# A change to a kernel

A Trainium2 kernel in Tile. Each change is traced through the code before it is run; then its result is given, and at the end why.

## The inputs

From the reference program:

~~~python
D_MODEL = 1024
BATCH = 1
SEQ = 1024
DEPTH = 1
DEC_BATCH = 1
DEC_SEQ = 64
PAST_LEN = 256
CHUNK = 64
Q_BLOCK = 128
HEAD_DIM = 64
FOX_HEADS = 4
DIFF_HEADS = 4
DIFF_DK = 32
DIFF_DV = 64
SB_HEADS = 4
GDN_HEADS = 4
GDN_DK = 64
GDN_DV = 64
CONV_WIDTH = 4
GDN_CHUNK = CHUNK
N_BRANCH = 4
BRANCH_W = 256
D_FF = -(-(8 * D_MODEL) // (3 * 256)) * 256
EPS = 1e-6
GDN_CONV_CH = GDN_HEADS * (2 * GDN_DK + GDN_DV)
FOX_COLS = 3 * FOX_HEADS * HEAD_DIM + FOX_HEADS
DIFF_COLS = 2 * DIFF_HEADS * 2 * DIFF_DK + DIFF_HEADS * DIFF_DV
SB_COLS = 3 * SB_HEADS * HEAD_DIM
GDN_COLS = GDN_CONV_CH + 2 * GDN_HEADS + GDN_HEADS * GDN_DV
GATE_COLS = N_BRANCH * D_MODEL
N_IN = FOX_COLS + DIFF_COLS + SB_COLS + GDN_COLS + GATE_COLS
SPLITS = (FOX_COLS, FOX_COLS + DIFF_COLS, FOX_COLS + DIFF_COLS + SB_COLS, FOX_COLS + DIFF_COLS + SB_COLS + GDN_COLS)
F32 = jnp.float32
kernel_name = 'hybrid_streaming_encoder_step'
_first_inputs = setup_inputs
_narrow_inputs = setup_inputs
~~~

The reference program's inputs, by name, type and shape:

~~~text
x_prompt: float32 [1, 1024, 1024]
x_sample: float32 [1, 64, 1024]
cache_fox_k: float32 [1, 1, 256, 4, 64]
cache_fox_v: float32 [1, 1, 256, 4, 64]
cache_fox_logf: float32 [1, 1, 256, 4]
cache_diff_k: float32 [1, 1, 256, 4, 64]
cache_diff_v: float32 [1, 1, 256, 4, 64]
cache_sb_k: float32 [1, 1, 256, 4, 64]
cache_sb_v: float32 [1, 1, 256, 4, 64]
state_gdn: float32 [1, 1, 4, 64, 64]
state_gdn_conv: float32 [1, 1, 3, 768]
norm1_g: float32 [1, 1024]
w_in: float32 [1, 1024, 7436]
b_fox_f: float32 [1, 4]
diff_lq1: float32 [1, 32]
diff_lk1: float32 [1, 32]
diff_lq2: float32 [1, 32]
diff_lk2: float32 [1, 32]
diff_subln_g: float32 [1, 64]
gdn_conv_w: float32 [1, 4, 768]
gdn_a_log: float32 [1, 4]
gdn_dt_bias: float32 [1, 4]
gdn_norm_g: float32 [1, 64]
w_branch: float32 [1, 4, 256, 1024]
w_out: float32 [1, 1024, 1024]
norm2_g: float32 [1, 1024]
w_ffn_gate: float32 [1, 1024, 2816]
w_ffn_up: float32 [1, 1024, 2816]
w_ffn_down: float32 [1, 2816, 1024]
final_norm_g: float32 [1024]
~~~

## The kernel

This version passes the check below. Parts that the changes do not touch are left out, as marked.

~~~python
import math
from contextlib import ExitStack
import concourse.bass as bass
import concourse.tile as tile
from concourse import mybir
from concourse.masks import make_identity
from concourse._compat import with_exitstack
F16 = mybir.dt.float16
BF16 = mybir.dt.bfloat16
F32 = mybir.dt.float32
AF = mybir.ActivationFunctionType
ALU = mybir.AluOpType
AX = mybir.AxisListType
PSUM = bass.MemoryType.PSUM
P = 128
D = 1024
KD = D // P
SEQ, SMP, PAST = 1024, 64, 256
T = SEQ + SMP
NT = 9
NH = 4
BW = 256
DFF = 2816
KF = DFF // P
EPS = 1e-6
OFF_FOX, OFF_DIFF, OFF_SB, OFF_GDN, OFF_GATE = 0, 772, 1540, 2308, 3340
OFF_ABZ = OFF_GDN + 768
PIECES = [(0, 364), (364, 364), (728, 360)]
WS = 32.0
IWS = 1.0 / WS
PS = 1024.0
IPS = 1.0 / PS
BIG = 1e30
LAM_INIT = 0.8 - 0.6 * math.exp(0.0)
HT = T // 2
GROUPS = (2, 4, 4, 4, 4, 4)
HSLOT = 6
PAIRED = (8, 0, 4, 1, 5, 2, 6, 3, 7)
QORD = (7, 6, 5, 4, 3, 2, 8, 1, 0)
FILL_SB, FILL_FOX, FILL_DIFF, FILL_GDN = 0.0143, 0.006, 0.0155, 8
def rows(t):
    return P if t < 8 else SMP
@with_exitstack
def tile_hybrid_encoder(ctx, tc, i, o):
    nc = tc.nc
    act, vec, gps, pe, sync = nc.scalar, nc.vector, nc.gpsimd, nc.tensor, nc.sync
    def acopy(out, in_, scale=1.0):
        return act.activation(out, in_, AF.Copy, scale=scale)
    def stt(out, in0, s, in1, op0, op1):
        return vec.scalar_tensor_tensor(out=out, in0=in0, scalar=s, in1=in1, op0=op0, op1=op1)
    def tt(out, in0, in1, op, eng=None):
        return (eng or vec).tensor_tensor(out=out, in0=in0, in1=in1, op=op)
    def ts(out, in0, s1, s2, op0, op1=None, eng=None):
        if op1 is None:
            return (eng or vec).tensor_scalar(out=out, in0=in0, scalar1=s1, scalar2=None, op0=op0)
        return (eng or vec).tensor_scalar(out=out, in0=in0, scalar1=s1, scalar2=s2, op0=op0, op1=op1)
    def bc(ap, shape):
        return ap.to_broadcast(shape)
    cp = ctx.enter_context(tc.tile_pool(name="const", bufs=1))
    gs_ = ExitStack()
    gs = gs_.enter_context(tc.tile_pool(name="gs", bufs=1, side="right"))
    up = ctx.enter_context(tc.tile_pool(name="u", bufs=1))
    wp = ctx.enter_context(tc.tile_pool(name="w", bufs=2, reuse_waits="tile"))
    pp_ = ExitStack()
    pp = pp_.enter_context(tc.tile_pool(name="ps", bufs=1, space=PSUM))
    def pd(name="pd"):
        return pp.tile([P, 512], F32, tag="d", name=name, bufs=2)
    def psc(name="psc"):
        return pp.tile([P, 512], F32, tag="s", name=name, bufs=3)
    def pso(name="pso"):
        return pp.tile([P, 512], F32, tag="o", name=name, bufs=1)
    def pgd(name="pgd"):
        return pp.tile([P, 512], F32, tag="g", name=name, bufs=2)
    ident = gs.tile([P, P], F32, name="ident")
    make_identity(nc, ident)
    identb = gs.tile([P, P], BF16, name="identb")
    vec.tensor_copy(identb, ident)
    mh = cp.tile([P, 1], F32, name="mh")
    vec.memset(mh, -0.5)
    mhb = gs.tile([P, 64], F32, name="mhb")
    vec.memset(mhb, -0.5)
    def afsel(t, cols, cm, base, op, fill):
        gps.affine_select(out=t, in_=t, compare_op=op, fill=fill, base=base, pattern=cols, channel_multiplier=cm)
    mk_fox = gs.tile([P, P], BF16, name="mk_fox")
    mk_sb = gs.tile([P, P], BF16, name="mk_sb")
    mk_diff = gs.tile([P, P], BF16, name="mk_diff")
# ... lines 87 to 91 left out
    vec.memset(mk_diff[0:64, 64:128], -BIG)
    def load_unit(parts, n, kk=8):
        with tc.high_priority():
            return load_unit_(parts, n, kk, wt("wh"), wt("wl"))
# ... lines 96 to 98 left out
    def wt(tag):
        pool = wp
        if w3:
            nwt[tag] = nwt.get(tag, 0) + 1
            if nwt[tag] % 3 == 0:
                pool = w3[0]
        return pool.tile([P, 8 * BW], F16, tag=tag, name=tag, bufs=2 if pool is wp else 1)
    def load_unit_(parts, n, kk, wh, wl, w32t=None):
        wh, wl = (a.rearrange("p (k c) -> p k c", k=8) for a in (wh, wl))
        for k0 in range(0, kk, 4):
            kn = min(4, kk - k0)
            w32 = w32t() if w32t else wp.tile([P, 4, BW], F32, tag="w32", name="w32", bufs=3)
# ... lines 111 to 121 left out
    def gemm_b(ps, n, xh, xl, tok, wu, N, ks=None):
        wh, wl = wu
        K = wh.shape[1] if ks is None else ks
        for k in range(K):
            a = xh[:, k, tok:tok + n]
            b = xl[:, k, tok:tok + n]
            pe.matmul(ps[:n, :N], lhsT=a, rhs=wh[:, k, :N], start=(k == 0), stop=False)
            pe.matmul(ps[:n, :N], lhsT=a, rhs=wl[:, k, :N], start=False, stop=False)
            pe.matmul(ps[:n, :N], lhsT=b, rhs=wh[:, k, :N], start=False, stop=(k == K - 1))
    def gemm_2(ps, n, xh, xl, tok, wa, wb, N):
        for k in range(KD):
            for x, q in ((xh, 0), (xh, 1), (xl, 0)):
                for h, w in enumerate((wa, wb)):
                    pe.matmul(ps[h * n:h * n + n, :N], lhsT=x[:, k, tok:tok + n], rhs=w[q][:, k, :N],
                              start=(k == 0 and x is xh and q == 0), stop=(k == KD - 1 and x is xl))
    def gemm_a(ps, wu, m0, xh, xl, off, n, K):
        wh, wl = wu
        for k in range(K):
            a = wh[:, k, m0:m0 + P]
            b = wl[:, k, m0:m0 + P]
            pe.matmul(ps[:, :n], lhsT=a, rhs=xh[:, k, off:off + n], start=(k == 0), stop=False)
            pe.matmul(ps[:, :n], lhsT=a, rhs=xl[:, k, off:off + n], start=False, stop=False)
            mm = pe.matmul(ps[:, :n], lhsT=b, rhs=xh[:, k, off:off + n], start=False, stop=(k == K - 1))
        return mm
    def rms_to(pool, xt, n, g_bc, outh, outl, tok):
        u32 = pool.tile([P, D], F32, tag="nu", name="u32", bufs=2)
        ss = pool.tile([P, 1], F32, tag="nss", name="ss", bufs=3)
        act.activation(u32[:n], xt[:n], AF.Square, accum_out=ss[:n])
        rs = pool.tile([P, 1], F32, tag="nrs", name="rs", bufs=3)
# ... lines 151 to 163 left out
    def xrows(t):
        return xp[t * P:(t + 1) * P] if t < 8 else xs
# ... lines 166 to 169 left out
    sp = sp_.enter_context(tc.tile_pool(name="sp", bufs=1, side="right", reuse_waits="tile"))
    pj = pj_.enter_context(tc.tile_pool(name="pj", bufs=1, side="right", reuse_waits="tile"))
    wa = wa_.enter_context(tc.tile_pool(name="wa", bufs=1, side="right", reuse_waits="tile"))
    u1 = up.tile([P, 2, KD, T], F16, tag="u", name="u1")
    uh, ul = u1[:, 0], u1[:, 1]
    with tc.tile_pool(name="n1", bufs=1, reuse_waits="tile") as n1:
        g1 = n1.tile([P, D], F32, name="g1")
        xts = []
        with tc.high_priority():
            for t in range(NT):
                xt = n1.tile([P, D], F32, tag="xt", name="xt", bufs=6)
                early = sync.dma_start(xt[:rows(t)], xrows(t))
                xts.append(xt)
                if t == 0:
                    sync.dma_start(g1, i["norm1_g"][0].partition_broadcast(P))
                    wua = load_unit_([(w_in, 0, OFF_ABZ, 264), (w_in, 0, OFF_FOX + 768, 4)], 268, 8,
                                     *(wa.tile([P, 8 * 268], F16, name="wa" + q) for q in "hl"),
                                     lambda: wa.tile([P, 4, 268], F32, tag="wa32", name="wa32", bufs=2))
# ... lines 188 to 192 left out
    KW = SEQ + PAST + SMP
    kd_ = {b: tc.dram_tile([KW, 1024 if b == "diff" else 512], F16, name="kd_" + b) for b in ("sb", "fox", "diff")}
    vd = {b: tc.dram_tile([KW, 512], F16, name="vd_" + b) for b in ("sb", "fox", "diff")}
    od = {b: tc.dram_tile([2, P, 2, T], F16, name="od_" + b) for b in ("sb", "fox")}
    gtd = {b: tc.dram_tile([D, T], F32, name="gtd_" + b) for b in ("sb", "fox", "diff", "gdn")}
    for b in ("diff", "gdn"):
        od[b] = tc.dram_tile([T, 512], F16, name="od_" + b)
    abf = gs.tile([P, NT, 12], F32, name="abf")
    vec.memset(abf, 0.0)
    gsm = gs.tile([P, 8], F32, name="gsm")
# ... lines 203 to 206 left out
    nega = gs.tile([P, 4], F32, name="nega")
    with tc.issue_after(early.ins):
        sync.dma_start(nega, i["gdn_a_log"][0].partition_broadcast(P))
    gnb = gs.tile([P, 64], F32, name="gnb")
# ... lines 211 to 213 left out
    wu = wua
    for t in range(NT):
        n = rows(t)
        ps = pd()
# ... lines 218 to 220 left out
        vec.tensor_scalar(out=abf[:n, t, 0:8], in0=ps[:n, 0:8], scalar1=IWS, scalar2=None, op0=ALU.mult)
        vec.tensor_scalar(out=abf[:n, t, 8:12], in0=ps[:n, 264:268], scalar1=IWS, scalar2=None, op0=ALU.mult)
        zt = pj.tile([P, BW], F32, tag="ev32", name="zt", bufs=4)
        acopy(zt[:n], ps[:n, 8:264], 0.5 * IWS)
        hp_.__exit__(None, None, None)
        zh = pj.tile([P, BW], F32, tag="ev32", name="zh", bufs=4)
# ... lines 227 to 232 left out
    fa = gs.tile([P, NT, 8], F32, name="fa")
    tt(fa[:, :, 0:4], abf[:, :, 8:12], bc(gsm[:, None, 0:4], [P, NT, 4]), ALU.add)
    tt(fa[:, :, 4:8], abf[:, :, 0:4], bc(gsm[:, None, 4:8], [P, NT, 4]), ALU.add)
    spl = gs.tile([P, NT, 8], F32, name="spl")
# ... lines 237 to 239 left out
    lf = gs.tile([P, NT + 2, 4], F32, name="lf")
    stt(lf[:, 0:NT], fa[:, :, 0:4], 0.0, spl[:, :, 0:4], ALU.min, ALU.subtract)
    gg = gs.tile([P, NT, 4], F32, name="gg")
# ... lines 243 to 245 left out
    beta = gs.tile([P, NT, 4], F32, name="beta")
# ... lines 247 to 254 left out
    cmp_ = cm_.enter_context(tc.tile_pool(name="cm", bufs=1, side="right", reuse_waits="tile"))
    cc_ = cmp_.tile([NH, 2, SEQ + PAST + SMP], F32, name="cc_")
    cT, cS = cc_[:, 0], cc_[:, 1]
    for t0, cols in (((0, 1, 2, 3), 0), ((4, 5, 6, 7), 512), ((9, 10, 8), 1024)):
        ps = psc("pct")
# ... lines 260 to 265 left out
    z4 = cmp_.tile([NH, SEQ], F32, name="z4")
    vec.memset(z4, 0.0)
    vec.tensor_tensor_scan(out=cS[:, 0:SEQ], data0=cT[:, 0:SEQ], data1=z4, initial=0.0, op0=ALU.add, op1=ALU.add)
    vec.tensor_tensor_scan(out=cS[:, SEQ:], data0=cT[:, SEQ:], data1=z4[:, 0:PAST + SMP], initial=0.0,
                           op0=ALU.add, op1=ALU.add)
# ... lines 271 to 275 left out
    def krow(t):
        return t * P if t < 8 else SEQ + PAST
    def put_k(b, src, s, n, row, r0=0):
        r = slice(r0, r0 + n)
        if b == "diff":
            ks = pj.tile([P, 8, 4, 32], F16, tag="ks", name="ks", bufs=4)
# ... lines 282 to 285 left out
        else:
            ks = pj.tile([P, NH, 2, 64], F16, tag="ks", name="ks", bufs=4)
# ... lines 288 to 291 left out
    def put_v(b, src, s, n, row, r0=0):
        r = slice(r0, r0 + n)
        vs = pj.tile([P, NH, 2, 64], F16, tag="vs", name="vs", bufs=4)
        s4 = src.rearrange("p (h e) -> p h e", h=NH)
        acopy(vs[r, :, 0, :], s4, s)
        stt(vs[r, :, 1, :], s4, s, vs[r, :, 0, :], ALU.mult, ALU.subtract)
        sync.dma_start(vd[b][row:row + n], vs[r].rearrange("p h l e -> p (h l e)"))
    def put_q(b, src, n, t):
        s = -IWS if b == "fox" else IWS
        if b == "diff":
            qs = pj.tile([P, 8, 2, 2, 32], F16, tag="qs", name="qs", bufs=5)
# ... lines 303 to 306 left out
        else:
            qs = pj.tile([P, NH, 2, 2, 64], F16, tag="qs", name="qs", bufs=5)
# ... lines 309 to 315 left out
    def proj_bank():
        nproj[0] += 1
        if not wide[0]:
            return pd()
        return (psc if nproj[0] % 2 else pd)()
    def project(b):
        off = br_off[b]
# ... lines 323 to 329 left out
        for which, name in zip((1, 2), br_out[b]):
            wu = load_unit([(w_in, 0, off + which * BW, BW)], BW)
            put = put_k if which == 1 else put_v
            for j in range(2):
                c32 = pj.tile([P, BW], F32, tag="ev32", name="c32", bufs=4)
                sync.dma_start(c32, i["cache_" + name][0, 0, j * P:(j + 1) * P].rearrange("p h e -> p (h e)"))
                put(b, c32, 1.0, P, SEQ + j * P)
            for t in (8, 0, 1, 2, 3, 4, 5, 6, 7):
# ... lines 338 to 346 left out
                with tc.high_priority():
                    if r0:
                        put_q(b, ps[:n, :BW], n, t)
                    e32 = pj.tile([P, BW], F32, tag="ev32", name="e32", bufs=4)
# ... lines 351 to 358 left out
    def qgeom(t):
        if t < 8:
            return P, 0, (t + 1) * P, [(j, P) for j in range(t + 1)]
        return SMP, SEQ, PAST + SMP, [(8, P), (9, P), (10, SMP)]
    def chunks(W):
        return [(c, min(512, W - c)) for c in range(0, W, 512)]
    def p_tiles(W, n):
        nb = (W + P - 1) // P
        st = at.tile([P, 2, 1024], F16, tag="st", name="st", bufs=3)
        sv = st.rearrange("p a b -> p (a b)")[:, :2 * nb * P].rearrange("p (a b) -> p a b", a=2)
        if W % P:
            vec.memset(sv[:n, :, W:], 0.0)
        pt = at.tile([P, 16, P], F16, tag="pt", name="pt", bufs=4)
        def transpose():
            sync.dma_start_transpose(out=pt[:, 0:2 * nb, 0:n], in_=sv[:n].rearrange("p a b -> p (a b)"))
            return lambda hl, j, ks: pt[:ks, hl * nb + j, 0:n]
        return sv, transpose
    def scores(ps, n, w, q0, q1, kk, col, mask, diag):
        two = q1 is not None
        last = mask is None and not two
        pe.matmul(ps[:n, :w], lhsT=q0, rhs=kk[:, col:col + w], start=True, stop=last)
        if mask is not None:
            pe.matmul(ps[:n, diag:diag + n], lhsT=identb[:n, :n], rhs=mask[:n, :n], start=False, stop=not two)
        if two:
            pe.matmul(ps[:n, :w], lhsT=q1, rhs=kk[:, col:col + w], start=False, stop=True)
    def pv_pair(b, pair, t, n, vt, vl, pts):
        ps = pso("pv")
        nb = len(vl)
        for j, (vi, ks) in enumerate(vl):
            for q, (vh, ph) in enumerate(((0, 0), (1, 0), (0, 1))):
                for hp in range(2):
                    pe.matmul(ps[64 * hp:64 * hp + 64, :n], lhsT=vt[:ks, vi, hp, vh, :],
                              rhs=pts[hp](ph, j, ks), start=(j == 0 and q == 0), stop=(j == nb - 1 and q == 2))
        os_ = at.tile([P, 2, P], F16, tag="os", name="os", bufs=2)
        acopy(os_[:, 0, :n], ps[:, :n], IPS)
        stt(os_[:, 1, :n], ps[:, :n], IPS, os_[:, 0, :n], ALU.mult, ALU.subtract)
        gps.dma_start(od[b][pair, :, :, t * P:t * P + n], os_[:, :, :n])
    def load_kv(b, pair):
        nk = 4 if b == "diff" else 2
        kT = []
        for q in range(0, nk, 2):
            k2 = at.tile([P, 2, KW], F16, tag="k", name="kT", bufs=3)
            sync.dma_start_transpose(out=k2, in_=kd_[b][:, (pair * nk + q) * P:(pair * nk + q + 2) * P])
            kT += [k2[:, 0], k2[:, 1]]
        vt = at.tile([P, 11, 2, 2, 64], F16, tag="v", name="vt", bufs=2)
# ... lines 404 to 408 left out
    def load_q(b, pair, t, n):
        qt = at.tile([P, 4, P], F16, tag="qt", name="qt", bufs=3)
        sync.dma_start_transpose(out=qt[:, :, 0:n], in_=qd[b][t * P:t * P + n, pair * 512:(pair + 1) * 512])
        return qt
    dense, side = [], []
    debt = [0.0]
    def drain(gens, last=None):
        while gens if last is None else last in gens:
            for _ in gens[0]:
                pass
            gens.pop(0)
    def fill(us):
        debt[0] += us
        debt[0] = min(debt[0], us + 4.0)
        while dense and debt[0] > 0:
            c = next(dense[0], None)
            if c is None:
                dense.pop(0)
            else:
                debt[0] -= c
        if side and next(side[0], None) is None:
            side.pop(0)
    def attend_sb():
        for pair in range(2):
            kT, vt = load_kv("sb", pair)
            for t in QORD:
# ... lines 435 to 437 left out
                for hp in range(2):
                    z = at.tile([P, 1024], F32, tag="wk", name="z", bufs=6)
                    e = at.tile([P, 1024], F32, tag="wk", name="e", bufs=6)
                    cu = at.tile([P, 1024], F32, tag="wk", name="cu", bufs=6)
# ... lines 442 to 462 left out
    def attend_fox():
        for pair in range(2):
            kT, vt = load_kv("fox", pair)
            ckb = cb.tile([P, 2, KW], F32, tag="ckb", name="ckb", bufs=1)
            for hp in range(2):
                gps.dma_start(ckb[:, hp], ckd[2 * pair + hp].partition_broadcast(P))
            for t in QORD:
                n, kc, W, vl = qgeom(t)
                qt = load_q("fox", pair, t, n)
                pts = []
                for hp in range(2):
                    s = at.tile([P, 1024], F32, tag="wk", name="s", bufs=6)
                    mn = at.tile([P, 4], F32, tag="sm", name="mn", bufs=6)
                    for c, (c0, w) in enumerate(chunks(W)):
                        ps = psc()
                        diag = W - n - c0 if c0 + w == W else None
                        scores(ps, n, w, qt[:, 2 * hp, :n], qt[:, 2 * hp + 1, :n], kT[hp], kc + c0,
                               mk_fox if diag is not None else None, diag)
                        vec.tensor_tensor_reduce(
                            out=s[:n, c0:c0 + w], in0=ps[:n, :w], in1=ckb[:n, hp, kc + c0:kc + c0 + w], scale=0.125,
                            scalar=(3e38 if c == 0 else mn[:n, c - 1:c]), op0=ALU.add, op1=ALU.min,
                            accum_out=mn[:n, c:c + 1])
                    act.activation(s[:n, :W], s[:n, :W], AF.Exp, scale=-1.0, bias=mn[:n, c:c + 1], accum_out=mn[:n, 2:3])
                    vec.reciprocal(mn[:n, 3:4], mn[:n, 2:3])
                    ts(mn[:n, 3:4], mn[:n, 3:4], PS, None, ALU.mult)
                    sv, tr = p_tiles(W, n)
                    acopy(sv[:n, 0, :W], s[:n, :W], mn[:n, 3:4])
                    stt(sv[:n, 1, :W], s[:n, :W], mn[:n, 3:4], sv[:n, 0, :W], ALU.mult, ALU.subtract)
                    pts.append(tr())
                fill(FILL_FOX * W)
                pv_pair("fox", pair, t, n, vt, vl, pts)
    lq = gs.tile([P, 4, 32], F32, name="lq")
# ... lines 495 to 498 left out
    lam = gs.tile([P, 2], F32, name="lam")
    vec.tensor_reduce(out=lam, in_=lq[:, 0:2], op=ALU.add, axis=AX.X)
    act.activation(lam, lam, AF.Exp)
    nlam = gs.tile([P, 1], F32, name="nlam")
    stt(nlam, lam[:, 1:2], -LAM_INIT, lam[:, 0:1], ALU.add, ALU.subtract)
    gsub = gs.tile([P, 64], F32, name="gsub")
# ... lines 505 to 507 left out
    SC = 32.0 ** -0.5
    def diff_out(pair, t, n, nb, vl, vt, hp, pt, o32):
# ... lines 510 to 515 left out
        t32 = at.tile([P, 64], F32, tag="t64", name="t32", bufs=2)
# ... lines 517 to 520 left out
        sq = at.tile([P, 2, 64], F32, tag="o32", name="sq", bufs=3)
        act.activation(sq[:n], o32[:n], AF.Square)
        ss = at.tile([P, 4], F32, tag="sm", name="ssd", bufs=6)
        vec.tensor_reduce(out=ss[:n, 0:2], in_=sq[:n], op=ALU.add, axis=AX.X)
# ... lines 525 to 528 left out
        os_ = at.tile([P, 2, 2, 64], F16, tag="osd", name="osd", bufs=2)
# ... lines 530 to 533 left out
    def attend_diff():
        for pair in range(2):
            kT, vt = load_kv("diff", pair)
            for t in QORD:
                n, kc, W, vl = qgeom(t)
                nb = len(vl)
                o32 = at.tile([P, 2, 64], F32, tag="o32", name="o32", bufs=3)
                qt = load_q("diff", pair, t, n)
                for hp in range(2):
                    sm = at.tile([P, 16], F32, tag="sm16", name="sm16", bufs=4)
                    pr = []
                    ch = chunks(W)
                    for c in range(2):
                        p = at.tile([P, 1024], F32, tag="wk", name="p", bufs=6)
                        pss = []
                        for cc, (c0, w) in enumerate(ch):
                            ps = psc()
                            m = mk_diff if (t < 8 and c0 + w == W) else None
                            scores(ps, n, w, qt[:, 2 * hp + c, :n], None, kT[2 * hp + c], kc + c0, m, W - n - c0)
                            vec.tensor_reduce(out=sm[:n, 2 * c + cc:2 * c + cc + 1], in_=ps[:n, :w], op=ALU.max, axis=AX.X)
                            pss.append(ps)
                        nm = sm[:n, 4 + c:5 + c]
                        if len(ch) == 2:
                            tt(nm, sm[:n, 2 * c:2 * c + 1], sm[:n, 2 * c + 1:2 * c + 2], ALU.max)
                            ts(nm, nm, -SC, None, ALU.mult)
                        else:
                            ts(nm, sm[:n, 2 * c:2 * c + 1], -SC, None, ALU.mult)
                        for cc, (c0, w) in enumerate(ch):
                            act.activation(p[:n, c0:c0 + w], pss[cc][:n, :w], AF.Exp, scale=SC, bias=nm,
                                           accum_out=sm[:n, 6 + 2 * c + cc:7 + 2 * c + cc])
                        if len(ch) == 2:
# ... lines 565 to 582 left out
    XG = 3 + SEQ + 3 + SMP
    def gdn_project(xg):
        for u2 in range(3):
            wu = load_unit([(w_in, 0, OFF_GDN + u2 * BW, BW)], BW)
            for m in range(2):
                for off, n in PIECES:
                    ps = pd()
                    gemm_a(ps, wu, m * P, uh, ul, off, n, KD)
                    np_ = min(n, SEQ - off)
                    with tc.high_priority():
                        acopy(xg[:, 2 * u2 + m, 3 + off:3 + off + np_], ps[:, :np_], IWS)
                        if np_ < n:
                            acopy(xg[:, 2 * u2 + m, XG - SMP:], ps[:, np_:n], IWS)
# ... lines 596 to 601 left out
    eg = gs.tile([P, 2, 36], F32, name="eg")
    last_tanh = [None]
    def gdn_pass1(g1p, xg):
        ubd = g1p.tile([P, P], F32, name="ubd")
# ... lines 606 to 608 left out
        half = g1p.tile([P, 2, P], F32, name="half")
# ... lines 610 to 613 left out
        ps = pgd("pgc")
# ... lines 615 to 617 left out
        gc = g1p.tile([P, 3, 36], F32, name="gc")
        vec.tensor_copy(gc.rearrange("p a b -> p (a b)"), ps[:, 0:108])
        act.activation(eg, gc[:, 1:3], AF.Exp)
        egc = g1p.tile([P, 36], F32, name="egc")
        act.activation(egc, gc[:, 0], AF.Exp)
        ekd = g1p.tile([P, 36], F32, name="ekd")
# ... lines 624 to 627 left out
        fac = g1p.tile([P, NT, 6, NH], F32, name="fac")
# ... lines 629 to 637 left out
        gcs = g1p.tile([36, P], F32, name="gcs")
# ... lines 639 to 641 left out
        dT = g1p.tile([P, 36, 64], F32, name="dT")
        for c in range(2):
            sync.dma_start(dT[64 * c:64 * c + 64], gcd[:, c].partition_broadcast(64))
        mge = g1p.tile([P, 64], F32, name="mge")
# ... lines 646 to 648 left out
        wc = g1p.tile([P, 6, 4], F32, name="wc")
# ... lines 650 to 653 left out
        def scores_of(t, n, gt, rec2):
# ... lines 655 to 663 left out
            a32 = g1p.tile([P, NH, 64], F32, tag="a32", name="a32", bufs=1)
            n32 = g1p.tile([P, NH, 64], F32, tag="n32", name="n32", bufs=2)
# ... lines 666 to 674 left out
        for grp in range(2):
            lo = 512 * grp
            width = 512 if grp == 0 else 512 + 3 + SMP
            sT = g1p.tile([P, 6, 579], F32, tag="sT", name="sT", bufs=1)
            for j in range(6):
# ... lines 680 to 687 left out
                th = g1p.tile([P, 579], F32, tag="th", name="th", bufs=1)
# ... lines 689 to 696 left out
            for t in (range(0, 4) if grp == 0 else range(4, 9)):
# ... lines 698 to 703 left out
                nat = g1p.tile([P, 8, 64], F32, tag="nat", name="nat", bufs=2)
                acopy(nat[:n].rearrange("p a e -> p (a e)"), pa[:n])
                sq = g1p.tile([P, 8, 64], F32, tag="sqg", name="sqg", bufs=1)
                act.activation(sq[:n].rearrange("p a e -> p (a e)"), pa[:n], AF.Square)
                rr = g1p.tile([P, 8], F32, tag="rr", name="rr", bufs=2)
# ... lines 709 to 711 left out
                ff = g1p.tile([P, 6, NH], F32, tag="ff", name="ff", bufs=2)
                tt(ff[:n, 0:2], fac[:n, t, 0:2], bc(rr[:n, None, 0:4], [n, 2, NH]), ALU.mult, eng=gps)
                tt(ff[:n, 2:6], fac[:n, t, 2:6], bc(rr[:n, None, 4:8], [n, 4, NH]), ALU.mult, eng=gps)
                tv = g1p.tile([P, 6, NH, 64], F32, tag="tv", name="tv", bufs=1)
# ... lines 716 to 718 left out
                stg = g1p.tile([P, 5, NH, 2, 64], F16, tag="stg", name="stg", bufs=1)
# ... lines 720 to 726 left out
                gt = g1p.tile([P, 4, NH, P], F16, tag="gt", name="gt", bufs=2)
                sync.dma_start_transpose(out=gt.rearrange("p v h t -> p (v h) t")[:, :, 0:n],
                                         in_=stg[:n, 1:5].rearrange("p v h l e -> p (v h l e)"))
                rec1 = g1p.tile([P, 1536], F16, tag="rec1", name="rec1", bufs=1)
                rec2 = g1p.tile([P, 1536], F16, tag="rec2", name="rec2", bufs=2)
# ... lines 732 to 736 left out
                vb = g1p.tile([P, NH, 64], F32, tag="vb", name="vb", bufs=1)
# ... lines 738 to 748 left out
    def gdn_solve():
        NP = 17 * NH
        with tc.tile_pool(name="gp2", bufs=1, side="right", reuse_waits="tile") as g2p:
            X = g2p.tile([NP, 2, 32, 32], F32, name="X")
            tmp = g2p.tile([NP, 512], F32, name="tmpx")
# ... lines 754 to 772 left out
    def new_state(S32, Sh, Sl):
        acopy(Sh, S32, 16.0)
        stt(Sl, S32, 16.0, Sh, ALU.mult, ALU.subtract)
    def gdn_seq(g3):
        ttbd = []
        for q in range(2):
            a = g3.tile([P, 2, NH, P], F16, name=f"ttbd{q}")
# ... lines 780 to 782 left out
        for q in range(2):
            a = g3.tile([P, NH, 64], F32, name=f"tt32{q}")
# ... lines 785 to 788 left out
        for q in range(2):
            a = g3.tile([P, 2, NH, 64], F16, name=f"vh{q}")
            vec.memset(a, 0.0)
            vhs.append(a)
        def fresh_state():
            return (g3.tile([P, NH, 64], F16, tag="Sh", name="Sh", bufs=2),
                    g3.tile([P, NH, 64], F16, tag="Sl", name="Sl", bufs=2))
        S32p = g3.tile([P, NH, 64], F32, name="S32p")
        S32s = g3.tile([P, NH, 64], F32, name="S32s")
# ... lines 798 to 800 left out
        for t in [8] + list(range(8)):
# ... lines 802 to 808 left out
            t11 = g3.tile([P, NH, 32], F32, tag="t11", name="t11", bufs=2)
            y21 = g3.tile([P, NH, 32], F32, tag="y21", name="y21", bufs=2)
# ... lines 811 to 833 left out
            rec1 = g3.tile([P, 1536], F16, tag="rec1", name="rec1b", bufs=1)
            rec2 = g3.tile([P, 1536], F16, tag="rec2", name="rec2b", bufs=2)
# ... lines 836 to 839 left out
            qe = g3.tile([P, NH, P], F16, tag="qe", name="qe", bufs=2)
# ... lines 841 to 853 left out
            u0 = g3.tile([P, NH, 64], F32, tag="u0", name="u0", bufs=2)
            acopy(u0[:n].rearrange("p h e -> p (h e)"), pu[:n, 0:256], 16.0)
            kc = g3.tile([P, NH, P], F16, tag="kc", name="kc", bufs=2)
# ... lines 857 to 859 left out
            zt = g3.tile([P, BW], F32, tag="zt", name="ztg", bufs=2)
# ... lines 861 to 863 left out
            for c in range(nch):
# ... lines 865 to 870 left out
                S1 = g3.tile([P, NH, 64], F32, tag="S1", name="S1", bufs=2)
                tt(S1, S32, bc(e4[:, :, None], [P, NH, 64]), ALU.mult)
                vn = g3.tile([P, NH, 64], F32, tag="vn", name="vn", bufs=2)
# ... lines 874 to 898 left out
            sq = g3.tile([P, NH, 64], F32, tag="sqo", name="sqo", bufs=1)
            pov = po[:n, 0:256].rearrange("p (h e) -> p h e", h=NH)
            act.activation(sq[:n], pov, AF.Square)
            ss = g3.tile([P, NH], F32, tag="sso", name="sso", bufs=2)
            vec.tensor_reduce(out=ss[:n], in_=sq[:n], op=ALU.add, axis=AX.X)
            ts(ss[:n], ss[:n], 2.0 ** -18 / 64, EPS, ALU.mult, ALU.add, eng=gps)
            tt(ss[:n], ss[:n], mhb[:n, 0:NH], ALU.pow, eng=gps)
            tt(z4g[:n], z4g[:n], bc(ss[:n, :, None], [n, NH, 64]), ALU.mult)
            tt(z4g[:n], z4g[:n], pov, ALU.mult)
            os_ = g3.tile([P, 2, BW], F16, tag="osg", name="osg", bufs=2)
            acopy(os_[:n, 0], zt[:n])
            tt(os_[:n, 1], zt[:n], os_[:n, 0], ALU.subtract)
            gps.dma_start(od["gdn"][t * P:t * P + n], os_[:n].rearrange("p l c -> p (l c)"))
    bidx = {"fox": 0, "diff": 1, "sb": 2, "gdn": 3}
    def spill_gates(b, sp):
        j = bidx[b]
        for d2 in range(4):
            wu = load_unit([(w_in, 0, OFF_GATE + j * D + d2 * BW, BW)], BW)
            for m in range(2):
                d = 2 * d2 + m
                for off, n in PIECES:
                    pg = pd("pgs")
                    gemm_a(pg, wu, m * P, uh, ul, off, n, KD)
                    th = sp.tile([P, 364], F32, tag="ths", name="ths", bufs=2)
                    with tc.high_priority():
                        acopy(th[:, :n], pg[:, :n], 0.5 * IWS)
                    gps.dma_start(gtd[b][d * P:(d + 1) * P, off:off + n], th[:, :n])
                    yield 3.7
    with tc.tile_pool(name="gp1", bufs=1, side="right", reuse_waits="tile") as g1p:
        xg = g1p.tile([P, 6, XG], F32, name="xg")
        vec.memset(xg[:, :, 0:3], 0.0)
        with tc.issue_after(early.ins):
            for j in range(6):
                sync.dma_start(xg[:, j, 3 + SEQ:6 + SEQ], i["state_gdn_conv"][0, 0][:, j * P:(j + 1) * P].rearrange("w p -> p w"))
# ... lines 933 to 941 left out
    at = ap_.enter_context(tc.tile_pool(name="at", bufs=1, reuse_waits="tile"))
# ... lines 943 to 945 left out
    with tc.issue_after(pre.ins):
        side.append(gdn_solve())
        attend_sb()
    drain(dense)
    drain(side)
    pj_.close()
    cb_ = ExitStack()
    cb = cb_.enter_context(tc.tile_pool(name="cb", bufs=1, side="right", reuse_waits="tile"))
    gd_ = ExitStack()
    g3 = gd_.enter_context(tc.tile_pool(name="gp3", bufs=1, side="right", reuse_waits="tile"))
    dense += [spill_gates(b, sp) for b in gtd]
    side.append(gdn_seq(g3))
    attend_fox()
    drain(side)
    gd_.close()
    cb_.close()
    br_ = ExitStack()
    brp = br_.enter_context(tc.tile_pool(name="br", bufs=1, side="right", reuse_waits="tile"))
    attend_diff()
    drain(dense)
    ap_.close()
    gp_ = ExitStack()
    mT = up.tile([P, 2, KD, T], F16, tag="u", name="mT")
    w3p = ctx.enter_context(tc.tile_pool(name="w3", bufs=1, reuse_waits="tile"))
    w3.append(w3p)
    w_out = i["w_out"][0]
    wus = []
    def load_out(c):
        if len(wus) < 3:
            slots = [wt("wh"), wt("wl")]
        else:
            slots = [w3p.tile([P, 8 * BW], F16, name="wo" + q) for q in "hl"]
        wus.append((c, load_unit_([(w_out, 0, c * BW, BW)], BW, 8, *slots)))
    gt_pool = gp_.enter_context(tc.tile_pool(name="gates", bufs=1, reuse_waits="tile"))
    wbr = i["w_branch"][0]
    pbk = (psc, pgd, psc, pgd, psc)
    nb_ = [0]
    mg = [(brp if d < 3 else gt_pool).tile([P, T], F32, tag=f"mg{d}", name=f"mg{d}") for d in range(KD)]
    order = ("sb", "fox", "diff", "gdn")
    for bi, b in enumerate(order):
        j = bidx[b]
        oT = brp.tile([P, 2, 2, T], F16, tag="oT", name="oT", bufs=2)
        if b in ("sb", "fox"):
            for pr in range(2):
                gps.dma_start(oT[:, :, pr], od[b][pr])
        else:
            sync.dma_start_transpose(out=oT.rearrange("p l r t -> p (l r) t"), in_=od[b])
        wbh = brp.tile([P, 2, D], F16, tag="wbh", name="wbh", bufs=2)
        wbl = brp.tile([P, 2, D], F16, tag="wbl", name="wbl", bufs=2)
        for k in range(2):
            w32 = wp.tile([P, 4, BW], F32, tag="w32", name="wb32", bufs=3)
            wv = w32.rearrange("p a b -> p (a b)")[:, :D]
            sync.dma_start(wv, wbr[j, k * P:(k + 1) * P])
            acopy(wbh[:, k], wv, WS)
            stt(wbl[:, k], wv, WS, wbh[:, k], ALU.mult, ALU.subtract)
        last = bi == len(order) - 1
        for c in {1: (1, 2), 2: (3, 0)}.get(bi, ()):
            load_out(c)
        for d, (off, n) in [(d, PIECES[p]) for p in (0, 2, 1) for d in range(KD)] if last else \
                [(d, p) for d in range(KD) for p in PIECES]:
            th = (brp if bi == 0 else gt_pool).tile([P, 364], F32, tag=("th0" if bi == 0 else "th"), name="thg",
                                                    bufs=(4 if bi == 0 else 12))
            sync.dma_start(th[:, :n], gtd[b][d * P:(d + 1) * P, off:off + n])
            act.activation(th[:, :n], th[:, :n], AF.Tanh)
            pt = pbk[nb_[0] % len(pbk)]("ptb")
            nb_[0] += 1
            last_ptb = gemm_a(pt, (wbh, wbl), d * P, oT[:, 0], oT[:, 1], off, n, 2)
            if bi == 0:
                stt(mg[d][:, off:off + n], th[:, :n], 1.0, pt[:, :n], ALU.add, ALU.mult)
            else:
                stt(th[:, :n], th[:, :n], 1.0, pt[:, :n], ALU.add, ALU.mult)
                tt(mg[d][:, off:off + n], mg[d][:, off:off + n], th[:, :n], ALU.add,
                   eng=vec if (d % 3 == 2 if last else off >= 728) else gps)
            if last:
                sl = slice(off, off + n)
                acopy(mT[:, 0, d, sl], mg[d][:, sl], 0.5 * IWS)
                stt(mT[:, 1, d, sl], mg[d][:, sl], 0.5 * IWS, mT[:, 0, d, sl], ALU.mult, ALU.subtract)
    gp_.close()
    br_.close()
    sp_.close()
    gs_.close()
    xp_ = ctx.enter_context(tc.tile_pool(name="X", bufs=1, reuse_waits="tile"))
    X = xp_.tile([P, 2, 28, HT], F16, name="X")
    op_ = ExitStack()
    opool = op_.enter_context(tc.tile_pool(name="op", bufs=1, reuse_waits="tile"))
    x2p = ctx.enter_context(tc.tile_pool(name="x2", bufs=1, side="right", reuse_waits="tile"))
    Sp = ctx.enter_context(tc.tile_pool(name="S", bufs=1, side="right", reuse_waits="tile"))
    x2a = x2p.tile([P, NT, D], F32, name="x2a")
    x2 = [x2a[:, t] for t in range(NT)]
    g2 = opool.tile([P, D], F32, tag="g2", name="g2")
# ... lines 1036 to 1039 left out
    HK = D // 2
    def norm_into(xt, n, u32, junk):
        ss = opool.tile([P, 1], F32, tag="nss", name="ss", bufs=3)
        act.activation(junk[:n], xt[:n], AF.Square, accum_out=ss[:n])
        rs = opool.tile([P, 1], F32, tag="nrs", name="rs", bufs=3)
        ts(rs[:n], ss[:n], 1.0 / D, EPS, ALU.mult, ALU.add, eng=gps)
        tt(rs[:n], rs[:n], mh[:n], ALU.pow, eng=gps)
        stt(u32[:n], xt[:n], rs[:n], g2[:n], ALU.mult, ALU.mult)
    xlo = [None]
    def norm_pair(xa, xb, n, col, last=False):
        ua = opool.tile([P, 2, HK], F32, tag="nu", name="ua", bufs=2)
        ub = opool.tile([P, 2, HK], F32, tag="nu", name="ub", bufs=2)
        T3_ = opool.tile([P, 3, HK], F32, tag="nT", name="nT", bufs=1)
# ... lines 1053 to 1063 left out
        for src, b0, nb in ((ua, 0, 2), (ub, 2, 2), (T3_, 4, 3)):
            if last and b0 == 2:
                yield
            sh = opool.tile([P, 3, HK], F16, tag="nst", name="nsh", bufs=4)
            sl = opool.tile([P, 3, HK], F16, tag="nst", name="nsl", bufs=4)
            acopy(sh[:n, :nb], src[:n])
            xlo[0] = tt(sl[:n, :nb], src[:n], sh[:n, :nb], ALU.subtract)
            for hl, st in ((0, sh), (1, sl)):
                sync.dma_start_transpose(out=X[:, hl, 4 * b0:4 * (b0 + nb), col:col + n],
                                         in_=st[:n, :nb].rearrange("p a b -> p (a b)"))
    pob = (pd, pgd, pd, pgd)
    def out_tile(t, c, wu):
        n = rows(t)
        ps = pob[nb_[0] % len(pob)]("pout")
        nb_[0] += 1
        with tc.issue_after(last_ptb.ins):
            gemm_b(ps, n, mT[:, 0], mT[:, 1], t * P, wu, BW)
        cs = slice(c * BW, (c + 1) * BW)
        stt(x2[t][:n, cs], ps[:n, :BW], IWS, x2[t][:n, cs], ALU.mult, ALU.add)
    def out_pair(t):
        if 4 <= t < 8:
            return norm_pair(x2[t - 4], x2[t], P, (t - 4) * P, t == PAIRED[-1])
        return norm_pair(x2[8], None, 32, 4 * P) if t == 8 else iter(())
    def out_sample():
        for (ca, wa_), (cb2, wb_) in (wus[0:2], wus[2:4]):
            ps = pob[nb_[0] % len(pob)]("pout")
            nb_[0] += 1
            with tc.issue_after(last_ptb.ins):
                gemm_2(ps, SMP, mT[:, 0], mT[:, 1], 8 * P, wa_, wb_, BW)
            for r, c in ((slice(0, SMP), ca), (slice(SMP, P), cb2)):
                cs = slice(c * BW, (c + 1) * BW)
                stt(x2[8][r, cs], ps[r, :BW], IWS, x2[8][r, cs], ALU.mult, ALU.add)
        up_ = opool.tile([P, 2, HK], F32, tag="nu", name="xup", bufs=2).rearrange("p a b -> p (a b)")
# ... lines 1097 to 1109 left out
    HS = 0.125
    FPC = ((0, 256, ((0, 256),)), (256, 288, ((0, 256), (256, 32))))
    with tc.tile_pool(name="ps2", bufs=1, space=PSUM) as pf:
        hbig = up.tile([P, HSLOT, 2, T], F16, tag="u", name="hT")
        def bank(tag):
            return pf.tile([P, 512], F32, tag=tag, name="p" + tag, bufs=2)
        def w32t(k, c):
            a = wp.tile([P, 4, BW], F32, tag="w32", name="w32f", bufs=3)
            return a.rearrange("p a b -> p (a b)")[:, :k * c].rearrange("p (k c) -> p k c", k=k)
        def ffn_weights(f):
            with tc.high_priority():
# ... lines 1121 to 1124 left out
                if f == 1:
                    wait_x = tc.issue_after(xlo[0].ins)
                    wait_x.__enter__()
                S = Sp.tile([P, 2, 4, P], F32, tag="S", name="S", bufs=1)
# ... lines 1129 to 1131 left out
                def split(h, l, src):
                    acopy(h, src, WS)
                    stt(l, src, WS, h, ALU.mult, ALU.subtract)
# ... lines 1135 to 1148 left out
        XB = {"B11": 0, "B21": 1, "T3": 2, "B22": 3, "T1": 4, "T2": 5, "T4": 6}
        def prod(ps, w, xb, c0, n, start, after=None):
            wh, wl = w
            b0 = 4 * XB[xb]
            with tc.issue_after(after) if after is not None else ExitStack():
                for k in range(4):
                    xh_, xl_ = X[:, 0, b0 + k, c0:c0 + n], X[:, 1, b0 + k, c0:c0 + n]
                    pe.matmul(ps[:, :n], lhsT=wh[:, k], rhs=xh_, start=(start and k == 0), stop=False, skip_group_check=not start)
                    pe.matmul(ps[:, :n], lhsT=wh[:, k], rhs=xl_, start=False, stop=False, skip_group_check=not start)
                    mm = pe.matmul(ps[:, :n], lhsT=wl[:, k], rhs=xh_, start=False, stop=(k == 3), skip_group_check=not start)
            return mm
        ft = None
        def ffn_block(f, piece_major=False):
# ... lines 1162 to 1165 left out
            def tmp(tag):
                if ft is not None:
                    return ft.tile([P, 288], F32, tag=tag, name=tag, bufs=2)
                if tag == "p1":
                    t0.append(opool.tile([P, 3, 256], F32, tag="nst", name="t0", bufs=4))
                return t0[0][:, ("p1", "U2", "p5").index(tag)]
            def tmp2(tag):
                if ft is not None:
                    return ft.tile([P, 2, 288], F32, tag=tag, name=tag, bufs=2)
                if tag == "s2":
                    t0.append(opool.tile([P, 2, 2, 256], F32, tag="g2", name="t2", bufs=1))
                return t0[1][:, ("s2", "c2").index(tag)]
# ... lines 1178 to 1228 left out
            if piece_major:
# ... lines 1230 to 1236 left out
                ft = ctx.enter_context(tc.tile_pool(name="ft", bufs=1, side="right", reuse_waits="tile"))
# ... lines 1238 to 1244 left out
        def down(f0, hts):
            K = len(hts)
# ... lines 1247 to 1267 left out
        fp = ctx.enter_context(tc.tile_pool(name="ff", bufs=1, reuse_waits="tile"))
        acc = {}
        gf = fp.tile([P, D], F32, name="gf")
# ... lines 1271 to 1281 left out
        xo = fp.tile([SMP, D], F32, name="xo")
        sync.dma_start(xo, x2[8][SMP:])
        tt(x2[8][:SMP], x2[8][:SMP], xo, ALU.add)
        for t in (8, 0, 1, 2, 3, 4, 5, 6, 7):
            n = rows(t)
            ss = fp.tile([P, 2], F32, tag="fss", name="fss", bufs=4)
            xh = [x2[t][:n, c * HK:(c + 1) * HK] for c in range(2)]
            dst = o["y_prompt"][0, t * P:(t + 1) * P] if t < 8 else o["y_sample"][0]
            for c in range(2):
                sq = fp.tile([P, HK], BF16, tag="fsq", name="fsq", bufs=2)
# ... lines 1292 to 1302 left out
_INS = ["x_prompt", "x_sample", "cache_fox_k", "cache_fox_v", "cache_fox_logf", "cache_diff_k", "cache_diff_v",
# ... lines 1304 to 1306 left out
def _state(pre, n):
    kv = (1, 1, n, 4, 64)
    return [(pre + "fox_k", kv), (pre + "fox_v", kv), (pre + "fox_logf", (1, 1, n, 4)), (pre + "diff_k", kv),
            (pre + "diff_v", kv), (pre + "sb_k", kv), (pre + "sb_v", kv), (pre + "gdn_state", (1, 1, 4, 64, 64)),
            (pre + "gdn_conv", (1, 1, 3, 768))]
_OUTS = [("y_prompt", (1, 1024, 1024)), ("y_sample", (1, 64, 1024))] + _state("p_", 1024) + _state("s_", 64)
def kernel(**inputs):
# ... lines 1314 to 1319 left out
    arrays, ins, outs = {}, {}, {}
    for name in _INS:
        a = _np.ascontiguousarray(inputs[name])
        arrays[f"in_{name}_dram"] = a
        ins[name] = nc.dram_tensor(f"in_{name}_dram", a.shape, _mybir.dt.from_np(a.dtype), kind="ExternalInput").ap()
    for name, shape in _OUTS:
        outs[name] = nc.dram_tensor(f"out_{name}_dram", shape, _mybir.dt.float32, kind="ExternalOutput").ap()
# ... lines 1327 to 1331 left out
~~~

## The check

Each version is built for the chip and then run in the instruction-level simulator with its race detector on. The run must end, and the outputs must be finite and agree with the reference within bounds. A version can fail by a data race, a semaphore race, a deadlock, NaN or inf, wrong values, a read of memory that it has not written, or a refusal by the build. The simulator fills memory that was never written with NaN and refuses most reads of bytes that still belong to an earlier tile. Tile gives a tile its slot at its first write; tiles of one tag take their slots in the order in which the code first writes them, while other ready work may be reordered; a deadlock over slots is found when the kernel is built. The race detector takes semaphore waits and drains, with what follows from them, as order. Queue order serves between TensorE's matmuls and transposes, except in the row-tile case below; on another engine it does not order a compute instruction's write after an earlier compute instruction's read, whatever the distance. It also counts as data races, when nothing orders them, two engines on one PSUM bank and 32-partition quadrant, reads included; two matmuls from different row tiles of one tiling mode into one bank and quadrant; and two Pool instructions in which different Q7 cores both read or both write the same 16 partitions, the cores being counted from each operand's start partition. A wait on an engine's compute instruction covers its earlier compute instructions. Most reads of SBUF or PSUM bytes last written under another tensor's name are refused, padding included.

## Change 1, to the kernel above

~~~diff
--- before.py
+++ after.py
@@ -376,11 +376,12 @@
     def scores(ps, n, w, q0, q1, kk, col, mask, diag):
         two = q1 is not None
         last = mask is None and not two
-        pe.matmul(ps[:n, :w], lhsT=q0, rhs=kk[:, col:col + w], start=True, stop=last)
+        mm = pe.matmul(ps[:n, :w], lhsT=q0, rhs=kk[:, col:col + w], start=True, stop=last)
         if mask is not None:
             pe.matmul(ps[:n, diag:diag + n], lhsT=identb[:n, :n], rhs=mask[:n, :n], start=False, stop=not two)
         if two:
             pe.matmul(ps[:n, :w], lhsT=q1, rhs=kk[:, col:col + w], start=False, stop=True)
+        return mm
     def pv_pair(b, pair, t, n, vt, vl, pts):
         ps = pso("pv")
         nb = len(vl)
@@ -549,7 +550,9 @@
                         for cc, (c0, w) in enumerate(ch):
                             ps = psc()
                             m = mk_diff if (t < 8 and c0 + w == W) else None
-                            scores(ps, n, w, qt[:, 2 * hp + c, :n], None, kT[2 * hp + c], kc + c0, m, W - n - c0)
+                            mm = scores(ps, n, w, qt[:, 2 * hp + c, :n], None, kT[2 * hp + c], kc + c0, m, W - n - c0)
+                            if pair == 1 and t == 3:
+                                gate_mark[0] = mm
                             vec.tensor_reduce(out=sm[:n, 2 * c + cc:2 * c + cc + 1], in_=ps[:n, :w], op=ALU.max, axis=AX.X)
                             pss.append(ps)
                         nm = sm[:n, 4 + c:5 + c]
@@ -910,6 +913,7 @@
             tt(os_[:n, 1], zt[:n], os_[:n, 0], ALU.subtract)
             gps.dma_start(od["gdn"][t * P:t * P + n], os_[:n].rearrange("p l c -> p (l c)"))
     bidx = {"fox": 0, "diff": 1, "sb": 2, "gdn": 3}
+    gate_mark = [None]
     def spill_gates(b, sp):
         j = bidx[b]
         for d2 in range(4):
@@ -918,7 +922,8 @@
                 d = 2 * d2 + m
                 for off, n in PIECES:
                     pg = pd("pgs")
-                    gemm_a(pg, wu, m * P, uh, ul, off, n, KD)
+                    with tc.issue_after(gate_mark[0].ins) if b == "gdn" else ExitStack():
+                        gemm_a(pg, wu, m * P, uh, ul, off, n, KD)
                     th = sp.tile([P, 364], F32, tag="ths", name="ths", bufs=2)
                     with tc.high_priority():
                         acopy(th[:, :n], pg[:, :n], 0.5 * IWS)
@@ -953,7 +958,7 @@
     cb = cb_.enter_context(tc.tile_pool(name="cb", bufs=1, side="right", reuse_waits="tile"))
     gd_ = ExitStack()
     g3 = gd_.enter_context(tc.tile_pool(name="gp3", bufs=1, side="right", reuse_waits="tile"))
-    dense += [spill_gates(b, sp) for b in gtd]
+    dense += [spill_gates(b, sp) for b in ("sb", "fox", "diff")]
     side.append(gdn_seq(g3))
     attend_fox()
     drain(side)
@@ -965,7 +970,6 @@
     drain(dense)
     ap_.close()
     gp_ = ExitStack()
-    mT = up.tile([P, 2, KD, T], F16, tag="u", name="mT")
     w3p = ctx.enter_context(tc.tile_pool(name="w3", bufs=1, reuse_waits="tile"))
     w3.append(w3p)
     w_out = i["w_out"][0]
@@ -982,8 +986,14 @@
     nb_ = [0]
     mg = [(brp if d < 3 else gt_pool).tile([P, T], F32, tag=f"mg{d}", name=f"mg{d}") for d in range(KD)]
     order = ("sb", "fox", "diff", "gdn")
+    late = spill_gates("gdn", sp)
+    ptb = []
     for bi, b in enumerate(order):
         j = bidx[b]
+        if bi == len(order) - 1:
+            for _ in late:
+                pass
+            mT = up.tile([P, 2, KD, T], F16, tag="u", name="mT")
         oT = brp.tile([P, 2, 2, T], F16, tag="oT", name="oT", bufs=2)
         if b in ("sb", "fox"):
             for pr in range(2):
@@ -999,7 +1009,7 @@
             acopy(wbh[:, k], wv, WS)
             stt(wbl[:, k], wv, WS, wbh[:, k], ALU.mult, ALU.subtract)
         last = bi == len(order) - 1
-        for c in {1: (1, 2), 2: (3, 0)}.get(bi, ()):
+        for c in {2: (1, 2), 3: (3, 0)}.get(bi, ()):
             load_out(c)
         for d, (off, n) in [(d, PIECES[p]) for p in (0, 2, 1) for d in range(KD)] if last else \
                 [(d, p) for d in range(KD) for p in PIECES]:
@@ -1009,13 +1019,15 @@
             act.activation(th[:, :n], th[:, :n], AF.Tanh)
             pt = pbk[nb_[0] % len(pbk)]("ptb")
             nb_[0] += 1
-            last_ptb = gemm_a(pt, (wbh, wbl), d * P, oT[:, 0], oT[:, 1], off, n, 2)
+            ptb.append(gemm_a(pt, (wbh, wbl), d * P, oT[:, 0], oT[:, 1], off, n, 2))
+            if len(ptb) % 3 == 0 and not last:
+                next(late, None)
             if bi == 0:
                 stt(mg[d][:, off:off + n], th[:, :n], 1.0, pt[:, :n], ALU.add, ALU.mult)
             else:
                 stt(th[:, :n], th[:, :n], 1.0, pt[:, :n], ALU.add, ALU.mult)
                 tt(mg[d][:, off:off + n], mg[d][:, off:off + n], th[:, :n], ALU.add,
-                   eng=vec if (d % 3 == 2 if last else off >= 728) else gps)
+                   eng=gps if last and d % 3 != 2 else vec)
             if last:
                 sl = slice(off, off + n)
                 acopy(mT[:, 0, d, sl], mg[d][:, sl], 0.5 * IWS)
@@ -1076,7 +1088,7 @@
         n = rows(t)
         ps = pob[nb_[0] % len(pob)]("pout")
         nb_[0] += 1
-        with tc.issue_after(last_ptb.ins):
+        with tc.issue_after(ptb[-1].ins):
             gemm_b(ps, n, mT[:, 0], mT[:, 1], t * P, wu, BW)
         cs = slice(c * BW, (c + 1) * BW)
         stt(x2[t][:n, cs], ps[:n, :BW], IWS, x2[t][:n, cs], ALU.mult, ALU.add)
@@ -1088,7 +1100,7 @@
         for (ca, wa_), (cb2, wb_) in (wus[0:2], wus[2:4]):
             ps = pob[nb_[0] % len(pob)]("pout")
             nb_[0] += 1
-            with tc.issue_after(last_ptb.ins):
+            with tc.issue_after(ptb[-1].ins):
                 gemm_2(ps, SMP, mT[:, 0], mT[:, 1], 8 * P, wa_, wb_, BW)
             for r, c in ((slice(0, SMP), ca), (slice(SMP, P), cb2)):
                 cs = slice(c * BW, (c + 1) * BW)
~~~

### Trace

1. Hunks in order.
 - `scores` returns its first matmul. No buffer changes.
 - `attend_diff` stores that matmul in `gate_mark[0]` when `pair == 1 and t == 3`.
 - `gate_mark = [None]` is added. In `spill_gates`, `gemm_a` for "gdn" is put under `tc.issue_after(gate_mark[0].ins)`: PSUM tag "d", tile `u1`, tags "wh"/"wl".
 - `dense` loses the "gdn" generator.
 - `mT` (pool `u`, tag "u", one slot) moves from before the branch loop to the start of its last trip.
 - `late = spill_gates("gdn", sp)` is advanced inside the branch loop; it touches tags "wh"/"wl"/"w32", "d" and "ths", and `gtd["gdn"]`.
 - The `load_out` trips move from bi 1 and 2 to bi 2 and 3.
 - `last_ptb` becomes the list `ptb`.
 - The `mg` additions change engine: VectorE everywhere except `last and d % 3 != 2`, which is gps.
 - `out_tile` and `out_sample` use `ptb[-1].ins`.

2. Is `gate_mark[0]` set before use? `attend_diff()` runs over both pairs and every t of QORD, 3 included. At t=3, W=512, so `chunks` gives one chunk; hp and c give four stores, and the last one stays. The closure finds `gate_mark`, defined before `attend_diff()` is called. `late` is first advanced in the branch loop, after that call. The edge points from a later matmul to an earlier one on the same engine, so it closes no cycle by itself.

3. Does `dense` still reach its end? It holds three generators, and `drain(dense)` after `attend_diff` empties it. The "gdn" one is not in it, so `gate_mark[0]` is never read as None.

4. How far does `late` get? It has 4 units × 2 m × 3 pieces = 24 yields. Each of bi 0, 1, 2 runs 8 × 3 = 24 `ptb` appends and calls `next` 8 times: 8, 16, 24. At bi 3, `for _ in late` finds only the end. Unit d2=0 is served by nexts 1–6, d2=1 by 7–12, d2=2 by 13–18, d2=3 by 19–24. All reads of `u1` are therefore written in the code before `mT` is made, and `mT` is first written in bi 3. The single "u" slot is freed by the last `gemm_a`, which does not need `mT`. That closes.

5. Is `gtd["gdn"]` written before it is read? The store `gps.dma_start(gtd[b]...)` precedes in the code the bi 3 `sync.dma_start(th[:, :n], gtd[b]...)`. Both go through a Tile DRAM tile of the same name, so Tile draws the wait. The pieces `(0,364),(364,364),(728,360)` cover 1088 columns. Pool `sp` is still open, since `sp_.close()` comes after the loop.

6. Banks: `late` takes `pd`, while the branch matmuls take `psc` and `pgd`. Tags "s" (3), "d" (2) and "g" (2) are separate tiles in separate banks. `acopy(th...)` frees each "d" tile. No bank is shared.

7. The engine change: `tt(mg..., th...)` has SBUF operands only and is legal on VectorE or gps. All operands start at partition 0. It closes.

8. The weight slots. `wt` counts once `w3` is non-empty: `nwt[tag] = nwt.get(tag, 0) + 1`, and every third call takes `w3[0]` with bufs 1; the others take `wp` with bufs 2. `w3.append(w3p)` is before the loop. In the old version only three `load_out` calls counted: 1 → wp, 2 → wp, 3 → w3, and the fourth had its own `wo` tiles. All four of `wus` were resident at once. The initialisation of `nwt` is in a left-out line; `nwt.get(tag, 0)` and the old arrangement of 1, 2, 3 agree with an empty dictionary.

9. Does the count still come out so? `load_unit` also calls `wt("wh"), wt("wl")`, so the units of `late` now count.
 - bi 0, next 1: d2=0, count 1, wp.
 - bi 0, next 7: d2=1, count 2, wp.
 - bi 1, next 13: d2=2, count 3, w3.
 - bi 2 start: `load_out(1)`, count 4, wp; it reuses the slot of d2=0.
 - bi 2 start: `load_out(2)`, count 5, wp; it reuses the slot of d2=1.
 - bi 2, next 19: d2=3, count 6, w3.
 - bi 3 start: `load_out(3)`, `len(wus)` is 2, so `wt` again: count 7, and 7 % 3 = 1, so wp.
 - bi 3 start: `load_out(0)`, `len(wus)` is 3, own `wo` tiles.
 Tag "wh" in `wp` has two slots, held by columns c=1 and c=2. The tile for c=3 must wait until one of those is released.

10. Can c=1 or c=2 be released first? Their readers are `gemm_2` in `out_sample` and `gemm_b` in `out_tile`, all after the branch loop. The first trip of `out_sample` reads `wus[0:2]`, that is c=1 and c=2, and needs no c=3. But release needs every reader, the `out_tile` calls for t=0..7 included. The second trip of `out_sample` reads `wus[2:4]`, c=3 and c=0, into the next tile of `pob = (pd, pgd, pd, pgd)`. Its first write waits for c=3. Tiles of one tag are first written in code order, so each later tile of that tag waits behind it. `nb_` alternates the tags, so half of the following `out_tile` banks, with readers of c=1 or c=2 among them, stand behind the c=3 matmul. The c=3 load waits for those readers. That is a cycle.

11. Does it rest on the order of the calls? The loop that calls `out_tile` and `out_sample` is left out. What is printed points to tile-major order: PAIRED starts with 8, `out_pair(t)` normalises `x2[t - 4]` and `x2[t]` over their full D columns, and the passing code keeps four units at once. In tile-major order, t=0 with c=3 comes before t=4 with c=1 on the same alternating tags, so readers of c=1 stand behind a c=3 matmul too.

12. Does c=0 help? Each load takes two "w32" tiles (k0=0 and 4) of three slots. The two of c=3 are held until their split into the blocked "wh" tile; c=0 gets the third, and its second waits on c=3. So c=0 is stuck too, and the later FFN loads, which use the same tag, stand behind it.

13. Weighing. Marker, DRAM order, `mT`, banks and engines close. The slot count does not: the units of `late` shift the every-third rule, c=3 falls on a `wp` slot whose owner is read only by later code, and those reads sit behind a consumer of c=3. Nothing executed before this gives a race or NaN. The forecast is a deadlock over slots of "wh"/"wl", found when the kernel is built; what remains open is the order of the left-out calls.

Verdict before the run: it deadlocks (chance of passing: 9 in 100).

### Result

The version deadlocked.

~~~text
DeadlockException: Deadlock detected!
Tile wh_14714 (needed by I-14718, InstActivation from kernel.py::48) is waiting for a slot of tag 'wh' (without tag= or offset=, a tile's tag is its name) of pool 'w' (bufs=2); all of that tag's slots are held by wh_14159, wh_14169.
Tile w32f_16218 (needed by I-16220, InstDMACopy from kernel.py::1136) is waiting for a slot of tag 'w32' of pool 'w' (bufs=3); all of that tag's slots are held by w32_14716, w32_14720, w32f_16217.
If the tiles on a line above must be live at the same time, raise bufs= for their tag or give some of them another tag.
  line 1339, in kernel: with _tile.TileContext(nc, schedule_with_timeline_sim=True) as tc:
~~~

## Trying a fix

Steps 9 and 10 found it: wh_14714 is c=3 at count 7, behind wh_14159 and wh_14169, c=1 and c=2. Contrary to step 12, c=0 passes through the third w32 slot, which w32f_16217 then holds. The repair here gives c=3 the w3 slot.

~~~diff
--- before.py
+++ after.py
@@ -976,4 +976,6 @@
     wus = []
     def load_out(c):
+        if len(wus) == 2:
+            nwt.update(wh=2, wl=2)
         if len(wus) < 3:
             slots = [wt("wh"), wt("wl")]
~~~

With both counts at 2, c=3 becomes call 3 and takes w3, whose previous owner, the unit d2=3, is read only by instructions written earlier. Columns 1 and 2 keep the two wp slots and c=0 keeps its wo tiles. The count leaves at 3, as in the passing kernel, so later calls of wt keep their pools and space is unchanged. A fault hidden behind the deadlock, or a left-out use of nwt, remains the risk. Chance of passing: 82 in 100.

The patched version passed the check.

The run confirms that c=3 can take the `w3` slot, and that nothing hidden behind the deadlock fails the check; the patched version was not run on a chip. The patch cures the fault for the check and adds no explicit ordering edge; for its `w3` slot c=3 waits only for the unit d2=3 to release it. The change stays whole, with `late` spread over three branches. That `nwt` offers `update` was assumed from `nwt.get`, its definition being left out; the run bears it out. The marker edge and engine hunks were not tested alone.

## Why change 1 failed

The rule is in `wt`: once `w3` is filled, every third request per tag goes to it, whoever makes the request, and the others share two slots of pool `w`. Output columns that stay live together need distinct slots. Before the change c=1, c=2 and c=3 were the first requests counted once `w3` was filled, as 1, 2 and 3, so the third fell in `w3`; `late` added requests of its own to that count.

On a chip. The build stops while the instructions are being ordered, so no program exists and nothing reaches a chip.

The trace in hindsight. The forecast was right, and by the real cause: step 9 decided it by counting `wt` calls through both users, and step 10 gave the cycle. Step 12 is false where it says "c=0 is stuck too": c=0 splits into its own `wo` tiles, so the third `w32` slot frees itself and can serve both its loads. The message bears this out, since a later FFN tile already has that slot. So the step is also false where it says that the second tile of c=0 waits on c=3 and that the FFN loads stand behind c=0; what holds is that the two w32 tiles of c=3 stay held. Steps 10 and 11 rest on the left-out loop that calls `out_tile` and `out_sample`, and its tile-major order is a guess; the deadlock fits an order in which c=3 is needed before the other two are released, but prints no such line. Step 8's doubt about the start of `nwt` is settled, up to a multiple of three, by the two holders of `wh`, columns 1 and 2. The patch sets the counts only at c=3's request, so c=1 and c=2 still take the slots that the start gives them.

To carry over. When a generator that loads weights is interleaved with other loads through a counter that picks the pool, recount every request of both in code order and check that the tiles which must live together still get different slots.
